# A change to a kernel

A Trainium2 kernel in raw Bass. Each change is traced through the code before it is run; then its result is given, and at the end why.

## The inputs

From the reference program:

~~~python
D_MODEL = 1024
BATCH = 1
SEQ = 512
DEPTH = 1
N_HEADS = 8
HEAD_DIM = 64
V_DIM = 2 * HEAD_DIM
ROPE_THETA = 10000.0
Q_BLOCK = 128
SSM_GROUP = 16
SSM_GROUPS = 32
SSM_WIDTH = SSM_GROUP * SSM_GROUPS
SSM_STATE = 64
DT_MIN = 0.001
DT_MAX = 0.1
D_FF = 2816
CONV_WIDTH = 3
EPS = 1e-6
QK_COLS = N_HEADS * 2 * HEAD_DIM
V_COLS = N_HEADS * V_DIM
GATE_COLS = 2 * D_MODEL
IN_COLS = 2 * QK_COLS + V_COLS + SSM_WIDTH + GATE_COLS
N_ATTN_HEADS = 8
ATTN_WIDTH = N_ATTN_HEADS * HEAD_DIM
DILATED_PATTERNS = ((128, 1), (512, 4), (2048, 16))
SPAN = 128
MAX_DILATION = 16
PAD_MULT = MAX_DILATION * SPAN
LRU_WIDTH = D_MODEL // 2
N_LRU_BLOCKS = 8
LRU_BLOCK = LRU_WIDTH // N_LRU_BLOCKS
CONV_WIDTH_2 = 4
LRU_C = 8.0
MIX_WIDTH = ATTN_WIDTH + LRU_WIDTH
IN_WIDTH = 3 * ATTN_WIDTH + 2 * LRU_WIDTH
D_FF_2 = 4 * D_MODEL
NORM_EPS = 1e-6
_drawn_inputs = setup_inputs
def setup_inputs(seed=0):
    out = dict(first_inputs(seed))
    for name, value in second_inputs(seed + 1).items():
        if name != "x":
            out[name + "_2"] = value
    return out
def setup_inputs(seed=0):
    import zlib
    import numpy as np
    out = dict(_drawn_inputs(seed))
    spreads = {}
    factors = {'q_norm_gain': 4.401,
     'k_norm_gain': 5.575,
     'lambda_q1': 64.0,
     'subln_gain': 3.762,
     'ssm_a_re': 64.0,
     'ssm_a_im': 32.296,
     'ssm_log_dt': 34.336,
     'ssm_b_re': 45.744,
     'ssm_b_im': 46.008,
     'ssm_c_re': 45.88,
     'ssm_c_im': 45.752,
     'b_glu': 49.986,
     'norm2_gain': 3.644,
     'conv_b': 3.052,
     'b_rgate_2': 64.0,
     'b_igate_2': 64.0,
     'mix_norm_pre_2': 7.285,
     'mix_norm_post_2': 8.0,
     'mlp_norm_pre_2': 8.0,
     'mlp_norm_post_2': 8.0,
     'conv_b_2': 8.0}
    for name, (base, spread) in spreads.items():
        noise = np.random.default_rng([zlib.crc32(name.encode()), seed]).standard_normal(out[name].shape)
        drawn = base * np.exp(spread * noise) if base else spread * noise
        out[name] = __import__('jax').numpy.asarray(drawn.astype(out[name].dtype))
    for name, factor in factors.items():
        out[name] = (out[name] * factor).astype(out[name].dtype)
    return out
~~~

## The kernel

This version passes the check below. Parts that the changes do not touch are left out, as marked.

~~~python
from contextlib import ExitStack
import concourse.bass as bass
from concourse import mybir
P = 128
T = 512
D = 1024
KT = D // P
HEADS = 8
QB = T // P
FF1 = 2816 // P
FF2 = 4096 // P
SSM_T = 512 // P
LANE_T = 2048 // P
PAIRS = 4
LRU_T = 512 // P
CHUNK = 8
STEP = 8
NCH = T // STEP
GRP = 16
EPS = 1e-6
LAM_INIT = 0.8 - 0.6
# ... lines 22 to 28 stand in the diff
    return FIRST_ADDS + sum(KT - 1 if i in SPLIT_SUMS else KT - 2 for i in range(2, n))
SMALL = 221312
F32 = mybir.dt.float32
F32R = mybir.dt.float32r
BF16 = mybir.dt.bfloat16
ALU = mybir.AluOpType
ACT = mybir.ActivationFunctionType
AX = mybir.AxisListType
C_ID, C_ONES, C_BLK, C_MULT, C_EPS, C_EPS64, C_HPI, C_ROT = 0, 128, 256, 384, 896, 897, 898, 900
# ... lines 38 to 42 left out
for _n, _w in (("norm1", 8), ("norm2", 8), ("mix_pre", 8), ("mix_post", 8), ("mlp_pre", 8), ("mlp_post", 8),
# ... lines 44 to 51 left out
def ffn_order(tiles):
    n = len(chunks_of(tiles))
    out = [("up", 0)]
    for c in range(1, n):
        out += [("up", c), ("down", c - 1)]
    return out + [("down", n - 1)]
GATES_FIRST, GATES_LAST = (8, 9, 10, 11, 12, 13, 14, 15, 0, 1, 2, 3), (4, 5, 6, 7)
def unit_order():
# ... lines 60 to 65 left out
    for kind, c in ffn_order(FF1):
# ... lines 67 to 74 left out
    for kind, c in ffn_order(FF2):
# ... lines 76 to 78 left out
UNITS = unit_order()
UNIT = {name: n for n, name in enumerate(UNITS)}
TILE = {}
# ... lines 82 to 89 left out
        TILE[_n] = _o
# ... lines 91 to 108 left out
def aux_order():
    x, y, s = [("stat", 1), "lam", "kt"], [], []
# ... lines 111 to 131 left out
    x += [("stat", 2), ("stat", 3)]
    for t in range(LRU_T):
        x.append(("rg", t))
        y.append(("ig", t))
    for j in range(PAIRS + 1):
        if j > 0:
            for i in (0, 2):
                s += [("p", j - 1, i), ("p", j - 1, i + 1), ("t2", j - 1, i), ("t2", j - 1, i + 1)]
# ... lines 140 to 146 stand in the diff
XUSE, YUSE, SUSE = ({name: n for n, name in enumerate(names)} for names in aux_order())
def build(nc, weights, x_dram, consts, rope, masks, params, ssm_b, ssm_c, lru_w, out):
    with ExitStack() as ctx:
        def sb(name, shape, dt=F32, scope=ctx):
            return scope.enter_context(nc.sbuf_tensor(name, shape, dt))
        def sem(name):
            return ctx.enter_context(nc.semaphore(name))
        w_raw = sb("w_raw", [P, RING, KT, P])
        w_hi = sb("w_hi", [P, RING, KT, P], F32R)
        w_lo = sb("w_lo", [P, RING, KT, P], F32R)
        x_hi = sb("x_hi", [P, KT, T], F32R)
        x_lo = sb("x_lo", [P, KT, T], F32R)
        hid = sb("hid", [P, KT, T])
# ... lines 160 to 162 left out
        nrm, sqr = pairs[:, 0:2], pairs[:, 2:4]
        rstd = sb("rstd", [P, T])
# ... lines 165 to 172 left out
        cst, msk, prm, lam_t, lcf, soft, blocks, gain_swapped, both = small()
# ... lines 174 to 215 left out
        acc = sb("acc", [P, KT, T])
# ... lines 217 to 231 left out
        with ExitStack() as s:
            act2_hi = sb("act2_hi", [P, 2, CHUNK, T], F32R, scope=s)
            act2_lo = sb("act2_lo", [P, 2, CHUNK, T], F32R, scope=s)
            rel = sb("rel", [P, T], scope=s)
            rstd_sq = sb("rstd_sq", [P, T], scope=s)
            nrm_t = sb("nrm_t", [P, T], scope=s)
        sq_sum = {n: rstd_sq if n == 5 else rstd for n in range(1, 7)}
# ... lines 239 to 275 left out
        pg = [psum(f"pg{b}", [P, T]) for b in range(2)]
        px, py = psum("px", [P, T]), psum("py", [P, T])
        ps = [psum(f"ps{b}", [P, 2, T]) for b in range(2)]
        w_landed = [sem(f"w_landed{s}") for s in range(RING)]
        hi_done = sem("hi_done")
        lo_in = [sem(f"lo_in{s}") for s in range(RING)]
        tile_done = sem("tile_done")
        pg_free = [sem(f"pg_free{b}") for b in range(2)]
        px_full, px_free = sem("px_full"), sem("px_free")
        py_full, py_free = sem("py_full"), sem("py_free")
        ps_full, ps_free = sem("ps_full"), [sem(f"ps_free{b}") for b in range(2)]
        src_done, xhi_done, xlo_done = sem("src_done"), sem("xhi_done"), sem("xlo_done")
        x_landed = [sem(f"x_landed{n}") for n in range(4)]
        m_landed = sem("m_landed")
        c_landed, p_landed, s_landed, r_landed, l_landed, x2_landed = (
            sem(n) for n in ("c_landed", "p_landed", "s_landed", "r_landed", "l_landed", "x2_landed"))
        stored = sem("stored")
        sum_high, sum_low = sem("sum_high"), sem("sum_low")
        sq_done, sq_read, rstd_ready = sem("sq_done"), sem("sq_read"), sem("rstd_ready")
        both_made, h5_read = sem("both_made"), sem("h5_read")
        lane_act, lane_dve, lam_dve = sem("lane_act"), sem("lane_dve"), sem("lam_dve")
        e_made, g_made, scanned, states, toep_zero, kt_made = (
            sem(n) for n in ("e_made", "g_made", "scanned", "states", "toep_zero", "kt_made"))
        u_out, u_in, k_out, k_in = (sem(n) for n in ("u_out", "u_in", "k_out", "k_in"))
        swapped = [sem("swapped_k"), sem("swapped_q")]
        ones_made, lo_first, hi_second = sem("ones_made"), sem("lo_first"), sem("hi_second")
        sums_low, blocks_made = [sem("k_low"), sem("q_low"), sem("o_low")], sem("blocks_made")
        gelu_done, gate_done = sem("gelu_done"), sem("gate_done")
        act_c, dve_c = sem("act_c"), sem("dve_c")
# ... lines 305 to 311 stand in the diff
        ones = cst[:, C_ONES:C_ONES + P]
        block_ones = cst[:, C_BLK:C_BLK + P]
        mult = cst[:, C_MULT:C_MULT + T]
        ident_b = msk[:, M_ID:M_ID + P]
        def par(name, i=0):
            a, w = PARAMS[name]
            return prm[:, a + i:a + i + 1]
        def pars(name):
            a, w = PARAMS[name]
            return prm[:, a:a + w]
        def cc(i):
            return cst[:, i:i + 1]
        def lows(u):
            return 16 * (u // RING + (u % RING > 0))
        def evacuated(eng, name):
            eng.wait_ge(pg_free[TILE[name] % 2], TILE[name] // 2 + 1)
        def px_read(eng, name):
            eng.wait_ge(px_free, XUSE[name] + 1)
        def py_read(eng, name):
            eng.wait_ge(py_free, YUSE[name] + 1)
        def ps_read(eng, name):
            eng.wait_ge(ps_free[SUSE[name] % 2], SUSE[name] // 2 + 1)
# ... lines 334 to 340 stand in the diff
            for n in range(4):
                sp.dma_start(hid[:, 2 * n:2 * n + 2], x_dram[:, 2 * n:2 * n + 2]).then_inc(x_landed[n], 16)
            def weights_to(u):
                sp.dma_start(w_raw[:, u], weights[u].rearrange("p (k m) -> p k m", k=KT)).then_inc(w_landed[u], 16)
            sp.dma_start(prm[:], params).then_inc(p_landed, 16)
            weights_to(0)
            weights_to(1)
            sp.dma_start(cst[:], consts[:, 0:C_ROT]).then_inc(c_landed, 16)
            weights_to(2)
            weights_to(3)
            sp.dma_start(msk_raw, masks).then_inc(m_landed, 16)
            sp.dma_start(b_in[:], ssm_b).then_inc(s_landed, 16)
            sp.dma_start(c_in[:], ssm_c).then_inc(s_landed, 16)
            def next_weights(u):
                if u == RING:
                    sp.wait_ge(lo_first, 1)
                else:
                    sp.wait_ge(lo_in[u % RING], lows(u - RING))
                sp.dma_start(w_raw[:, u % RING], weights[u].rearrange("p (k m) -> p k m", k=KT))\
                    .then_inc(w_landed[u % RING], 16)
            for u in range(RING, 2 * RING):
                next_weights(u)
            for t in range(SSM_T):
                evacuated(sp, ("u", t))
                sp.dma_start(u_dram.rearrange("g i s c -> (g i) (s c)")[P * t:P * t + P], hid[:, t]).then_inc(u_out, 16)
                if t < 3:
                    next_weights(2 * RING + t)
            sp.wait_ge(u_out, 16 * SSM_T)
            for r in range(STEP):
                sp.dma_start(u_rows[GRP * r:GRP * r + GRP], u_dram[:, :, STEP - 1 - r, :].rearrange("g i c -> i g c"))\
                    .then_inc(u_in, 16)
            for u in range(2 * RING + 3, 16):
                next_weights(u)
            sp.wait_ge(kt_made, 1)
            sp.dma_start(k_dram.rearrange("(s j) i m -> (j i) s m", j=STEP), kt).then_inc(k_out, 16)
            sp.wait_ge(toep_zero, 1)
            sp.wait_ge(k_out, 16)
            for r in range(STEP):
                sp.dma_start(toep[GRP * r:GRP * r + GRP, :, GRP * (STEP - 1 - r):P],
                             k_dram[:, :, 0:GRP * (r + 1)].rearrange("g i m -> i g m")).then_inc(k_in, 16)
            def weights_range(first, end):
                inner, outer = -(-first // RING), end // RING
                for u in range(first, inner * RING):
                    next_weights(u)
                with sp.Fori(inner, outer) as r:
                    for s in range(RING):
                        sp.wait_ge(lo_in[s], r * 16 if s > 0 else r * 16 - 16)
                        sp.dma_start(w_raw[:, s], weights[r * RING + s].rearrange("p (k m) -> p k m", k=KT))\
                            .then_inc(w_landed[s], 16)
                for u in range(outer * RING, end):
                    next_weights(u)
            def swap_halves(h, name, n):
                evacuated(sp, (name, h))
                if h > 0:
                    sp.wait_ge(roped, 2 * h + n - 1)
                for b in range(0, P, 64):
                    sp.dma_start(kq_rot[b:b + 32, n], kq_raw[b + 32:b + 64, n]).then_inc(swapped[n], 16)
                    sp.dma_start(kq_rot[b + 32:b + 64, n], kq_raw[b:b + 32, n]).then_inc(swapped[n], 16)
            sent = 16
            for h in range(HEADS):
                for n, name in enumerate(("k", "q")):
                    for u in range(sent, UNIT[(name, h)] + 2 * RING - 1):
                        next_weights(u)
# ... lines 404 to 416 stand in the diff
                pool.wait_ge(hi_done, u + 1)
                pool.dma_start(w_lo[:, s], w_raw[:, s], accum_op=ALU.add).then_inc(lo_in[s], 16)
            for v in range(1, 11):
                lo(v, v % RING)
            ps_read(pool, (("er", 1), 0))
            ps_read(pool, (("er", 1), 1))
# ... lines 423 to 428 stand in the diff
                s, bank = u % RING, pg[o % 2]
                if u == 0:
                    pe.wait_ge(lo_first, 1)
                else:
                    pe.wait_ge(lo_in[s], lows(u))
                if o >= 2:
                    pe.wait_ge(pg_free[o % 2], o // 2)
                ks = list(ks)
                for n, k in enumerate(ks):
# ... lines 438 to 441 left out
                    wh, wl = w_hi[:, s, off + k, :], w_lo[:, s, off + k, :]
                    pe.matmul(bank[:], wh, xh(k), start=n == 0, stop=False)
                    pe.matmul(bank[:], wh, xl(k), start=False, stop=False)
                    last = pe.matmul(bank[:], wl, xh(k), start=False, stop=n == len(ks) - 1)
                last.then_inc(tile_done, 1)
            def named(name, xh, xl, **kw):
                tile(UNIT[name], TILE[name], xh, xl, **kw)
            def first_pair():
                def low(k):
                    return pe.matmul(pg[1][:], w_lo[:, 1, k, :], x_hi[:, k], start=False, stop=k == KT - 1)
                pe.wait_ge(lo_first, 1)
                for k in range(KT):
                    pe.wait_ge(xlo_done, SPLIT["norm1"] + k + 1)
                    pe.matmul(pg[0][:], w_hi[:, 0, k, :], x_hi[:, k], start=k == 0, stop=False)
                    pe.matmul(pg[0][:], w_hi[:, 0, k, :], x_lo[:, k], start=False, stop=False)
                    last = pe.matmul(pg[0][:], w_lo[:, 0, k, :], x_hi[:, k], start=False, stop=k == KT - 1)
                    if k == KT - 1:
                        last.then_inc(tile_done, 1)
                    if k == 0:
                        pe.wait_ge(hi_second, 1)
                    pe.matmul(pg[1][:], w_hi[:, 1, k, :], x_hi[:, k], start=k == 0, stop=False)
                    pe.matmul(pg[1][:], w_hi[:, 1, k, :], x_lo[:, k], start=False, stop=False)
                    if k == 5:
                        pe.wait_ge(lo_in[1], lows(1))
# ... lines 466 to 471 left out
                last.then_inc(tile_done, 1)
# ... lines 473 to 475 left out
            def x_use(name):
                if XUSE[name] > 0:
                    pe.wait_ge(px_free, XUSE[name])
# ... lines 479 to 486 left out
            def statistic(n, between=None):
                x_use(("stat", n))
                if n in SPLIT_SUMS:
                    pe.wait_ge(sum_low, SPLIT_SUMS.index(n) + 1)
                    pe.matmul(px[:], blocks[:, 0], pairs_r[:, 2], start=True, stop=False)
                    pe.matmul(px[:], blocks[:, 0], pairs_r[:, 3], start=False, stop=True).then_inc(px_full, 1)
                    return
                pe.wait_ge(sq_read, adds_until(n) + KT - 2)
                pe.matmul(px[:], ones, sq_sum[n][:], start=True, stop=False)
                if between is not None:
                    between()
                pe.wait_ge(sq_done, KT * n)
                pe.matmul(px[:], ones, sqr[:, (KT - 1) % 2], start=False, stop=True).then_inc(px_full, 1)
            pe.wait_ge(ones_made, 1)
            for k in range(FIRST_ON_PE):
                pe.wait_ge(sq_done, k + 1)
                pe.matmul(px[:], ones_first, sq_first[:, k], start=k == 0, stop=False)
            pe.wait_ge(sq_read, FIRST_ADDS)
            pe.matmul(px[:], ones_first, sq_sum[1][:], start=False, stop=False)
            pe.wait_ge(sq_done, KT)
            pe.matmul(px[:], ones_first, sq_first[:, KT - 1], start=False, stop=True).then_inc(px_full, 1)
# ... lines 508 to 510 left out
            pe.matmul(px[:, 0:2], ones, lam_t[:, 0:2], start=True, stop=True).then_inc(px_full, 1)
# ... lines 512 to 538 left out
            def kernels():
# ... lines 540 to 547 left out
                last.then_inc(px_full, 1)
# ... lines 549 to 597 left out
            def o_sums(h):
                y_use(("ssq_o", h))
                if h == HEADS - 1:
                    pe.wait_ge(o_sq, HEADS)
                    pe.matmul(py[:], ones, nrm[:, 0], start=True, stop=True).then_inc(py_full, 1)
                else:
                    pe.wait_ge(sums_low[2], h + 1)
                    pe.matmul(py[:], blocks[:, 0], sq_hi[2], start=True, stop=False)
                    pe.matmul(py[:], blocks[:, 0], sq_lo[:, 2], start=False, stop=True).then_inc(py_full, 1)
            def kq_sums(h, name, n):
# ... lines 608 to 610 left out
                pe.matmul(px[:], blocks[:, 1], sq_lo[:, n], start=False, stop=True).then_inc(px_full, 1)
# ... lines 612 to 629 left out
            for h in range(1, HEADS + 2):
# ... lines 631 to 641 left out
                if attends:
# ... lines 643 to 646 left out
                    last.then_inc(px_full, 1)
# ... lines 648 to 685 left out
            def early(i, part, bank, xh, xl, ahead_of=None):
                s = UNIT[("ff", i)] % RING
                for k in range(KT):
                    if ahead_of is not None:
                        ahead_of(k)
                    if i == 0:
                        pe.wait_ge(xlo_done, SPLIT["early"] + 2 * k + part + 1)
                    wh, wl = w_hi[:, s, k, :], w_lo[:, s, k, :]
                    pe.matmul(bank, wh, xh[:, k], start=k == 0, stop=False)
                    pe.matmul(bank, wh, xl[:, k], start=False, stop=False)
                    last = pe.matmul(bank, wl, xh[:, k], start=False, stop=k == KT - 1)
                return last
            def inside(n):
                return lambda k: statistic(n) if k == 6 else None
            def first_two():
                for i in range(2):
                    name = ("ff", i)
                    pe.wait_ge(lo_in[UNIT[name] % RING], lows(UNIT[name]))
                    pe.wait_ge(pg_free[TILE[name] % 2], TILE[name] // 2)
                    last = early(i, 0, pg[TILE[name] % 2][:], x_hi, x_lo,
                                 lambda k: statistic(4) if i == 0 and k == 3 else None)
                last.then_inc(h5_read, 1)
# ... lines 708 to 713 stand in the diff
                    a, b = chunks_of(tiles)[c]
                    if kind == "up":
                        begin = 2 if stat_n == 6 and a == 0 else a
                        for i in range(begin, b):
                            for n, up in enumerate(ups):
                                first = a == 0 and i == begin and n == 0
                                named((up, i), XH, XL, first_split=SPLIT[split_in] if first else None,
                                      ahead_of=inside(2) if first and stat_n == 3 else None)
                            if stat_n == 6 and i == KT + 3:
# ... lines 723 to 728 stand in the diff
            def lru_gate(t):
                for c, (bank, use, full, name) in enumerate(((px, x_use, px_full, "rg"), (py, y_use, py_full, "ig"))):
                    use((name, t))
                    if c == 0:
                        pe.wait_ge(xc_done, 3 * t + 3)
                        pe.wait_ge(l_landed, 16)
                    pe.matmul(bank[:], lru_b[:, c, t], xc[:, t], start=True, stop=True).then_inc(full, 1)
# ... lines 736 to 739 left out
            def scores2(j, i):
                bank, w = s_use(("p", j, i)), P * (i + 1)
                for c in range(2):
                    r = slice(64 * c, 64 * c + 64)
# ... lines 744 to 747 left out
            def turn2(j, i):
                bank = s_use(("t2", j, i))
                pe.wait_ge(combed, 4 * (HEADS + j) + i + 1)
                for c in range(2):
                    for b in range(i + 1):
                        last = pe.transpose(bank[:, c, P * b:P * b + P], pr2[:, i % 2, c, P * b:P * b + P], ident)
                last.then_inc(ps_full, 1)
            def values2(j, i):
# ... lines 756 to 758 left out
                for b in range(i + 1):
                    for c in range(2):
                        r = slice(64 * c, 64 * c + 64)
                        last = pe.matmul(py[r, P * i:P * i + P], vv2[:, b, r], pt2[i % 2][:, c, b, :],
# ... lines 763 to 765 left out
            def value_turns(j):
# ... lines 767 to 770 left out
                last.then_inc(px_full, 1)
            for j in range(PAIRS + 1):
# ... lines 773 to 779 left out
                if g >= 0:
                    evacuated(pe, ("k2", g))
                    evacuated(pe, ("q2", g))
# ... lines 783 to 797 left out
                if g >= 0:
                    px_read(pe, ("vt2", g))
# ... lines 800 to 807 left out
                    values2(g, 3)
                if 0 < j < PAIRS:
                    value_turns(j)
            M2H, M2L = model(mx2_hi, mx2_lo)
            def last_pair(k):
                if k >= 4:
                    pe.wait_ge(xlo_done, SPLIT["rec"] + k - 3)
                if k == 3:
# ... lines 816 to 839 stand in the diff
            def put(ins, s):
                ins.then_inc(s, 1)
                sent[s.name] = sent.get(s.name, 0) + 1
                return sent[s.name]
            def hi(u):
                if u >= len(UNITS):
                    return
                s = u % RING
                act.wait_ge(w_landed[s], 16 * (u // RING + 1))
                if u >= RING:
                    act.wait_ge(tile_done, TILES_AFTER[u - RING])
                act.activation(w_hi[:, s], w_raw[:, s], ACT.Copy)
                put(act.activation(w_lo[:, s], w_raw[:, s], ACT.Copy, scale=-1.0), hi_done)
            def ahead(name):
                hi(UNIT[name] + RING - 1)
            def done(name):
                act.wait_ge(tile_done, TILE[name] + 1)
                return pg[TILE[name] % 2][:]
            def free(ins, name):
                ins.then_inc(pg_free[TILE[name] % 2], 1)
            def px_ready(name):
                act.wait_ge(px_full, XUSE[name] + 1)
            def py_ready(name):
                act.wait_ge(py_full, YUSE[name] + 1)
            def split_hi(group, k, dst, src):
                act.wait_ge(src_done, SRC[group] + k + 1)
                put(act.activation(dst, src, ACT.Copy), xhi_done)
            def square(n, k, src):
                if k >= 2:
                    act.wait_ge(sq_read, adds_until(n) + max(1, k - 2))
                elif n > 1:
                    act.wait_ge(px_full, XUSE[("stat", n - 1)] + 1)
                put(act.activation(sqr[:, k % 2], src, ACT.Square), sq_done)
            def high_of_sum(n):
                act.wait_ge(sq_read, adds_until(n + 1))
                put(act.activation(pairs_r[:, 2], sq_sum[n][:], ACT.Copy), sum_high)
            def ln_and_exp():
                act.preload_act_table_set("natural_log_exp_and_others")
            def inverse_root(n, dst, power=-0.5):
                if n == 5:
                    ln_and_exp()
                px_ready(("stat", n))
                act.activation(dst[:], px[:], ACT.Ln, bias=soft[:, 0, 0:1] if n == 1 else cc(C_EPS), scale=1.0 / D).then_inc(px_free, 1)
                px_read(act, ("stat", n))
                put(act.activation(dst[:], dst[:], ACT.Exp, scale=power), rstd_ready)
# ... lines 885 to 899 left out
            for k in range(KT):
# ... lines 901 to 908 left out
                if k == 4:
                    act.wait_ge(c_landed, 16)
                    px_ready("lam")
                    act.activation(lam_t[:, 2:4], px[:, 0:2], ACT.Exp).then_inc(px_free, 1)
# ... lines 913 to 927 left out
            act.activation(blocks[:, 1], block_ones, ACT.Copy).then_inc(blocks_made, 1)
# ... lines 929 to 931 left out
            for n, g in enumerate(GATES_FIRST):
# ... lines 933 to 939 left out
                if n == 4:
                    px_ready("kt")
                    act.activation(rstd[:], px[:], ACT.Copy).then_inc(px_free, 1)
# ... lines 943 to 986 left out
            def head_root(use, n, eps, scale, ready):
                if use[0] == "ssq_o":
                    py_ready(use)
                    act.activation(kq_rs[:, n], py[:], ACT.Ln, bias=cc(eps), scale=scale).then_inc(py_free, 1)
                    py_read(act, use)
                else:
                    px_ready(use)
                    act.activation(kq_rs[:, n], px[:], ACT.Ln, bias=cc(eps), scale=scale).then_inc(px_free, 1)
# ... lines 995 to 1025 left out
            for h in range(1, HEADS + 2):
# ... lines 1027 to 1035 left out
                if attends:
                    px_ready(("vt", g))
                    act.activation(vv[:, g % 2], px[:].rearrange("p (j d) -> p j d", d=P), ACT.Copy).then_inc(px_free, 1)
# ... lines 1039 to 1044 left out
                if h >= 2:
                    py_ready(("pv", h - 2))
                    put(act.activation(sq_hi[2] if h <= HEADS else nrm[:, 0], py[:], ACT.Square), o_sq)
                    act.activation(hid[:, h - 2], py[:], ACT.Copy).then_inc(py_free, 1)
# ... lines 1049 to 1079 left out
            for m in range(KT):
                ahead(("attn", m))
                if m >= 2:
                    if m == 2:
                        act.wait_ge(xlo_done, SPLIT["o"] + KT)
                    act.dma_start(hid[:, m - 2], x_dram[:, m - 2]).then_inc(x2_landed, 16)
                split_hi("mix", m, mix_hi[:, m], mix(m))
                if m >= KT - 2:
                    act.dma_start(hid[:, m], x_dram[:, m]).then_inc(x2_landed, 16)
# ... lines 1089 to 1097 left out
            order = ffn_order(FF1)
            for kind, c in order:
                a, b = chunks_of(FF1)[c]
                if kind == "up":
                    if c >= 2:
                        act.wait_ge(tile_done, TILE[("down", c - 2, KT - 1)] + 1)
                    for i in range(a, b):
                        ahead(("fgate", i))
                        evacuated(act, ("fgate", i))
                        if i >= 2:
                            act.wait_ge(src_done, SRC["act"] + i - 1)
                        put(act.activation(cnv[:, i % 2, 0], cu[:, 0], ACT.Identity, bias=par("cb", i),
                                           scale=par("cw", 88 + i)), cnv_act)
# ... lines 1111 to 1114 left out
                        put(act.activation(cnv[:, i % 2, 1], cu[:, 1], ACT.Identity, bias=par("cb", FF1 + i),
                                           scale=par("cw", 88 + FF1 + i)), cnv_act)
# ... lines 1117 to 1132 left out
            def lru_gate(t):
                px_ready(("rg", t))
                act.activation(ra[:, t], px[:], ACT.Sigmoid, bias=par("b_r", t)).then_inc(px_free, 1)
                py_ready(("ig", t))
                act.activation(ii[:, t], py[:], ACT.Sigmoid, bias=par("b_i", t)).then_inc(py_free, 1)
            for t in range(LRU_T):
                ahead(("xr", t))
                evacuated(act, ("xr", t))
                put(act.activation(xc[:, t], sqr[:, t % 2], ACT.Identity, bias=par("cb2", t),
                                   scale=par("cw2", 12 + t)), xc_act)
# ... lines 1143 to 1154 left out
            def values2(j):
                px_ready(("vt2", j))
                act.activation(vv2[:], px[:].rearrange("p (b d) -> p b d", d=P), ACT.Copy).then_inc(px_free, 1)
# ... lines 1158 to 1198 left out
            act.wait_ge(tile_done, TILE[("gr", 3)] + 1)
            for m in range(KT):
                ahead(("out2", m))
                put(act.activation(x_hi[:, m], hid[:, m], ACT.Copy, scale=par("mlp_pre", m)), xhi_done)
                a = done(("out2", m))
                square(4, m, a)
                put(act.activation(a5_hi[:, m], a, ACT.Copy, scale=both[:, m:m + 1]), xhi_done)
                free(act.activation(acc[:, m], a, ACT.Copy), ("out2", m))
            inverse_root(4, rstd)
            ahead(("ff", 0))
            act.wait_ge(h5_read, 1)
            for k in range(KT):
                act.wait_ge(res_done, k + 1)
                put(act.activation(x_hi[:, k], hid[:, k], ACT.Copy, scale=par("mlp_pre", k)), xhi_done)
            order = ffn_order(FF2)
            for kind, c in order:
                a, b = chunks_of(FF2)[c]
                if kind == "up":
                    if c >= 2:
                        act.wait_ge(tile_done, TILE[("down2", c - 2, KT - 1)] + 1)
                    for i in range(a, b):
                        if i > 0:
                            ahead(("ff", i))
                        if i >= 2:
                            a_ff = done(("ff", i))
                            act.wait_ge(src_done, SRC["act2"] + i)
                            free(act.activation(rel[:], a_ff, ACT.Relu), ("ff", i))
                        split_hi("act2", i, act2_hi[:, c % 2, i - a], nrm[:, i % 2])
                        if 0 <= i - 2 < KT:
                            square(5, i - 2, hid[:, i - 2])
                        if i == KT + 2:
                            high_of_sum(5)
                        if i == KT + 4:
                            inverse_root(5, rstd_sq, -1.0)
                else:
                    if (kind, c) == order[-1]:
                        ln_and_exp()
                    for m in range(KT):
# ... lines 1237 to 1249 stand in the diff
            def put(ins, s):
                ins.then_inc(s, 1)
                sent[s.name] = sent.get(s.name, 0) + 1
                dve.wait_ge(s, sent[s.name])
            def link(ins):
                put(ins, dve_c)
            def done(name):
                dve.wait_ge(tile_done, TILE[name] + 1)
                return pg[TILE[name] % 2][:]
            def free(ins, name):
                ins.then_inc(pg_free[TILE[name] % 2], 1)
                evacuated(dve, name)
            def tt_(out_, a, b, op=ALU.mult):
                return dve.tensor_tensor(out_, a, b, op)
            def stt(out_, a, s, b, op0=ALU.mult, op1=ALU.mult):
                return dve.scalar_tensor_tensor(out_, a, s, b, op0, op1)
# ... lines 1266 to 1270 left out
            def root_ready(n):
                dve.wait_ge(rstd_ready, n)
            def add_squares(n, k):
                if 1 <= k < (KT if n in SPLIT_SUMS else KT - 1):
                    dve.wait_ge(sq_done, KT * (n - 1) + k + 1)
                    put(tt_(sq_sum[n][:], sqr[:, 0] if k == 1 else sq_sum[n][:], sqr[:, k % 2], ALU.add), sq_read)
            def low_of_sum(n):
                dve.wait_ge(sum_high, SPLIT_SUMS.index(n) + 1)
                put(tt_(pairs_r[:, 3], sq_sum[n][:], pairs_r[:, 2].bitcast(F32), ALU.subtract), sum_low)
            def scaled(group, m, gain, n, last=KT - 1):
                put(ts(nrm[:, m % 2], hid[:, m], par(gain, m), ALU.mult), src_done)
                for k in ([m - 1] if m > 0 else []) + ([m] if m == last else []):
                    if k == last:
                        low_of_sum(n)
                    split_lo(SPLIT[group] + k, x_lo[:, k], nrm[:, k % 2], x_hi[:, k])
            dve.memset(ones_first, 1.0).then_inc(ones_made, 1)
            dve.memset(soft[:, 0, 0:1], EPS).then_inc(ones_made, 1)
            for k in range(FIRST_ON_PE + 1, KT - 1):
                dve.wait_ge(sq_done, k + 1)
# ... lines 1290 to 1309 left out
            dve.tensor_tensor(w_lo[:, 0], w_raw[:, 0], w_hi[:, 0].bitcast(F32), ALU.subtract).then_inc(lo_first, 1)
# ... lines 1311 to 1618 left out
            def product(i):
                dve.wait_ge(silu_done, i + 1)
                put(tt_(hsrc[:, i % 2], cnv[:, i % 2, 0], cnv[:, i % 2, 1]), src_done)
            order = ffn_order(FF1)
# ... lines 1623 to 1695 left out
            for j in range(1, PAIRS + 1):
# ... lines 1697 to 1728 left out
                for t in GR_AT[j]:
                    split_lo(SPLIT["rec"] + t, mx2_lo[:, 4 + t], nrm[:, t % 2], mx2_hi[:, 4 + t])
                if g >= 0:
                    dve.wait_ge(pv2_hi, g + 1)
                    tt_(mx2_lo[:, g], py[:], mx2_hi[:, g].bitcast(F32), ALU.subtract).then_inc(py_free, 1)
                    py_read(dve, ("pv2", g))
            def gained_lo(n, dst, src, gain, hi_):
                dve.wait_ge(xhi_done, n + 1)
                put(stt(dst, src, gain, hi_.bitcast(F32), ALU.mult, ALU.subtract), xlo_done)
            for m in range(KT):
                gained_lo(SPLIT["early"] + 2 * m, x_lo[:, m], hid[:, m], par("mlp_pre", m), x_hi[:, m])
                add_squares(4, m)
                evacuated(dve, ("out2", m))
                gained_lo(SPLIT["early"] + 2 * m + 1, a5_lo[:, m], acc[:, m], both[:, m:m + 1], a5_hi[:, m])
            root_ready(4)
            def sum_of_two(i):
                h5_part = done(("ff", i))
                link(tt_(rel[:], ps[SUSE[("ffa", i)] % 2][:, 0], rstd[:]))
                free(tt_(rel[:], rel[:], h5_part, ALU.add), ("ff", i))
            def norm4_lo(k):
                gained_lo(SPLIT["norm4"] + k, x_lo[:, k], hid[:, k], par("mlp_pre", k), x_hi[:, k])
            for m in range(KT):
                link(stt(nrm_t[:], acc[:, m], par("mix_post", m), rstd[:]))
                put(tt_(hid[:, m], hid[:, m], nrm_t[:], ALU.add), res_done)
# ... lines 1753 to 1757 left out
            order = ffn_order(FF2)
            for kind, c in order:
                a, b = chunks_of(FF2)[c]
                if kind == "up":
                    for i in range(a, b):
                        if i == 1:
                            sum_of_two(1)
                        if i < 2:
                            put(stt(nrm[:, i % 2], rel[:], 0.0, rel[:], ALU.max, ALU.mult), src_done)
# ... lines 1767 to 1773 stand in the diff
                        if i == KT + 2:
# ... lines 1775 to 1793 stand in the diff
        return w[:, m * P:(m + 1) * P].reshape(-1, P, P).transpose(1, 0, 2)
    w_in, w_up, w_down = i["w_in"][0], i["w_up"][0], i["w_down"][0]
    w_in2, f_in, f_out = i["w_in_2"][0], i["w_ff_in_2"][0], i["w_ff_out_2"][0]
    def piece(name):
        kind, n = name[0], name[1]
        if kind in ("glu", "ssm"):
            w = i["w_glu"][0] if kind == "glu" else i["w_ssm_proj"][0]
            return np.concatenate([tiles(w, 2 * n), tiles(w, 2 * n + 1)], axis=1)
        if kind in ("down", "down2"):
            a, b = chunks_of(FF1 if kind == "down" else FF2)[n]
            w = (w_down if kind == "down" else f_out)[a * P:b * P]
            return tiles(w, name[2])
        w, m = {"q": (w_in, n), "k": (w_in, 8 + n), "v": (w_in, 16 + n), "u": (w_in, 24 + n), "gate": (w_in, 28 + n),
                "attn": (i["w_attn_proj"][0], n), "out": (i["w_out"][0], n), "fgate": (w_up, n),
                "fval": (w_up, FF1 + n), "q2": (w_in2, n), "k2": (w_in2, 4 + n), "v2": (w_in2, 8 + n),
                "xr": (w_in2, 12 + n), "gr": (w_in2, 16 + n), "out2": (i["w_out_2"][0], n), "ff": (f_in, n)}[kind]
        return tiles(w, m)
    out = np.zeros((len(UNITS), P, KT * P), np.float32)
    for n, name in enumerate(UNITS):
# ... lines 1813 to 1815 left out
def _constants():
# ... lines 1817 to 1830 left out
    c[:, C_EPS], c[:, C_EPS64], c[:, C_HPI] = EPS, 64 * EPS, np.pi / 2
# ... lines 1832 to 1839 left out
def _parameters(i):
    import numpy as np
    def cols(a):
# ... lines 1843 to 1848 left out
    parts = {
# ... lines 1850 to 1852 left out
        "qg": cols(np.tile(i["q_norm_gain"][0], 2)), "kg": cols(np.tile(i["k_norm_gain"][0], 2)),
# ... lines 1854 to 1894 left out
~~~

## The check

Each version is built for the chip and then run in the instruction-level simulator with its race detector on. The run must end, and the outputs must be finite and agree with the reference within bounds. A version can fail by a data race, a semaphore race, a deadlock, NaN or inf, wrong values, a read of memory that it has not written, or a refusal by the build. The simulator fills memory that was never written with NaN and refuses most reads of bytes that still belong to an earlier tile.

## Change 1, to the kernel above

~~~diff
--- before.py
+++ after.py
@@ -22,7 +22,8 @@
 TWO_PI = 6.283185307179586
 RING = 4
 BIG = 12582912.0
-ON_PE = 6
+ON_PE, ON_POOL, HALF = 4, 3, T // 2
+FIN_ORDER = (0, 4, 1, 5, 2, 6, 3, 7)
 FIRST_ON_PE, FIRST_ADDS = 3, 3
 SPLIT_SUMS = (2, 3, 5)
 def adds_until(n):
@@ -140,7 +141,7 @@
             y.append(("pv2", j - 1))
         if j < PAIRS:
             x.append(("vt2", j))
-    x += [("stat", n) for n in (4, 5, 6)]
+    x += [("stat", 4), ("stat", 5), ("half", 0), ("half", 1)]
     s += [("ffa", 0), ("ffa", 1)]
     return x, y, s
 EXPS = {name: n for n, name in enumerate(u for u in aux_order()[2] if u[0] in ("s", "p"))}
@@ -305,7 +306,7 @@
         roped, maxed, combed, o_sq, o_done = (sem(n) for n in ("roped", "maxed", "combed", "o_sq", "o_done"))
         rs_k, rs_q, rs_o = sem("rs_k"), sem("rs_q"), sem("rs_o")
         cnv_act, silu_done, res_done = sem("cnv_act"), sem("silu_done"), sem("res_done")
-        fin_mul, fin_pe, fin_act, fin_done = sem("fin_mul"), sem("fin_pe"), sem("fin_act"), sem("fin_done")
+        fin_mul, fin_pe, fin_act, fin_pool, fin_done = (sem(n) for n in ("fin_mul", "fin_pe", "fin_act", "fin_pool", "fin_done"))
         xc_act, xc_done, la_done, tt_dve, tt_act, lru_h = (sem(n) for n in ("xc_act", "xc_done", "la_done", "tt_dve", "tt_act", "lru_h"))
         pv2_hi, cnv_done, gelu2_done, acc_done = sem("pv2_hi"), sem("cnv_done"), sem("gelu2_done"), sem("acc_done")
         ident = cst[:, C_ID:C_ID + P]
@@ -334,7 +335,8 @@
         def ps_ready(eng, name):
             eng.wait_ge(ps_full, SUSE[name] + 1)
             return ps[SUSE[name] % 2]
-        fin_banks = [ps[0][:, 0], ps[0][:, 1], ps[1][:, 0], ps[1][:, 1], py[:], pg[TILE[("down2", 3, 6)] % 2][:]]
+        fin_banks = [ps[0][:, 0], ps[0][:, 1], ps[1][:, 0], ps[1][:, 1]]
+        halves = [slice(0, HALF), slice(HALF, T)]
         block = ctx.enter_context(nc.Block())
         @block.sync
         def _(sp):
@@ -404,13 +406,16 @@
                     sent = UNIT[(name, h)] + 2 * RING - 1
                     swap_halves(h, name, n)
             weights_range(sent, len(UNITS))
-            for k in (0, 1, 2, 3, 6, 4, 7, 5):
-                if k < ON_PE:
-                    sp.wait_ge(fin_act, k + 1)
-                else:
-                    sp.wait_ge(fin_done, k - ON_PE + 1)
-                sp.dma_start(out[:, k], hid[:, k]).then_inc(stored, 16)
-            sp.wait_ge(stored, 16 * KT)
+            for half, cols in enumerate(halves):
+                for k in FIN_ORDER:
+                    if k < ON_PE:
+                        sp.wait_ge(fin_act, ON_PE * half + k + 1)
+                    elif k < ON_PE + ON_POOL:
+                        sp.wait_ge(fin_pool, ON_POOL * half + k - ON_PE + 1)
+                    else:
+                        sp.wait_ge(fin_done, half + 1)
+                    sp.dma_start(out[:, k, cols], hid[:, k, cols]).then_inc(stored, 16)
+            sp.wait_ge(stored, 16 * 2 * KT)
         @block.gpsimd
         def _(pool):
             def lo(u, s):
@@ -423,6 +428,10 @@
             pool.memset(toep[:], 0.0).then_inc(toep_zero, 1)
             for v in range(11, len(UNITS)):
                 lo(v, v % RING)
+            for half, cols in enumerate(halves):
+                for k in range(ON_PE, ON_PE + ON_POOL):
+                    pool.wait_ge(fin_mul, KT * half + FIN_ORDER.index(k) + 1)
+                    pool.tensor_tensor(hid[:, k, cols], hid[:, k, cols], acc[:, k, cols], ALU.add).then_inc(fin_pool, 1)
         @block.tensor
         def _(pe):
             def tile(u, o, xh, xl, first_split=None, ks=range(KT), off=0, ahead_of=None):
@@ -708,6 +717,29 @@
                 for i in range(2):
                     bank = s_use(("ffa", i))
                     early(i, 1, bank[:, 0], a5_hi, a5_lo).then_inc(tile_done, 1)
+            def last_sum(half, part):
+                cols = halves[half]
+                if part == 0:
+                    x_use(("half", half))
+                    pe.wait_ge(sq_read, adds_until(6) + KT - 2)
+                    pe.matmul(px[:, cols], ones, sq_sum[6][:, cols], start=True, stop=False)
+                else:
+                    pe.wait_ge(sq_done, KT * 5 + KT + half)
+                    pe.matmul(px[:, cols], ones, sqr[:, (KT - 1) % 2, cols], start=False, stop=True).then_inc(px_full, 1)
+            def last_unit(name):
+                s, bank = UNIT[name] % RING, pg[TILE[name] % 2]
+                pe.wait_ge(lo_in[s], lows(UNIT[name]))
+                pe.wait_ge(pg_free[TILE[name] % 2], TILE[name] // 2)
+                for half, cols in enumerate(halves):
+                    for k in range(KT):
+                        if half == 1 and k in (2, 4):
+                            last_sum(0, k // 2 - 1)
+                        wh, wl = w_hi[:, s, k, :], w_lo[:, s, k, :]
+                        xh, xl = act2_hi[:, 1, k, cols], act2_lo[:, 1, k, cols]
+                        pe.matmul(bank[:, cols], wh, xh, start=k == 0, stop=False)
+                        pe.matmul(bank[:, cols], wh, xl, start=False, stop=False)
+                        last = pe.matmul(bank[:, cols], wl, xh, start=False, stop=k == KT - 1)
+                    last.then_inc(tile_done, 1)
             def ffn(tiles, ups, down, split_in, split_act, hi, lo_, stat_n):
                 order = ffn_order(tiles)
                 for kind, c in order:
@@ -723,6 +755,9 @@
                                 statistic(5)
                     else:
                         for m in range(KT):
+                            if stat_n == 6 and (kind, c, m) == order[-1] + (KT - 1,):
+                                last_unit((down, c, m))
+                                continue
                             named((down, c, m), lambda k: hi[:, c % 2, k], lambda k: lo_[:, c % 2, k], ks=range(b - a),
                                   first_split=SPLIT[split_act] + a if m == 0 else None)
             ffn(FF1, ("fgate", "fval"), "down", "norm2", "act", act_hi, act_lo, 3)
@@ -816,24 +851,26 @@
                     py_read(pe, ("pv2", PAIRS - 1))
             for m in range(KT):
                 named(("out2", m), M2H, M2L, ks=(4, 5, 6, 7, 0, 1, 2, 3), ahead_of=last_pair if m == 0 else None)
-            def residual(k):
+            def residual(k, cols):
                 if k == 0:
                     pe.wait_ge(res_done, KT)
-                if k == ON_PE - 1:
-                    evacuated(pe, ("down2", 3, 6))
-                pe.matmul(fin_banks[k], ident, hid[:, k], start=True, stop=False)
-            def product(k):
-                pe.wait_ge(fin_mul, k + 1)
-                pe.matmul(fin_banks[k], ident, acc[:, k], start=False, stop=True).then_inc(fin_pe, 1)
+                pe.matmul(fin_banks[k][:, cols], ident, hid[:, k, cols], start=True, stop=False)
+            def product(k, half):
+                pe.wait_ge(fin_mul, KT * half + FIN_ORDER.index(k) + 1)
+                pe.matmul(fin_banks[k][:, halves[half]], ident, acc[:, k, halves[half]], start=False, stop=True).then_inc(fin_pe, 1)
             first_two()
             ffn(FF2, ("ff",), "down2", "norm4", "act2", act2_hi, act2_lo, 6)
-            statistic(6, lambda: [residual(k) for k in range(2)])
-            for k in range(2, ON_PE - 1):
-                residual(k)
+            last_sum(1, 0)
+            residual(0, halves[0])
+            last_sum(1, 1)
+            for k in range(1, ON_PE):
+                residual(k, halves[0])
             for k in range(ON_PE):
-                if k == 2:
-                    residual(ON_PE - 1)
-                product(k)
+                product(k, 0)
+            for k in range(ON_PE):
+                residual(k, halves[1])
+            for k in range(ON_PE):
+                product(k, 1)
         @block.scalar
         def _(act):
             sent = {}
@@ -1237,13 +1274,21 @@
                         ahead(("down2", c, m))
                         if c == 0:
                             free(act.activation(acc[:, m], done(("down2", c, m)), ACT.Copy), ("down2", c, m))
-                        if (kind, c) == order[-1]:
-                            act.wait_ge(acc_done, m + 1)
+                        if (kind, c) == order[-1] and m < KT - 1:
+                            evacuated(act, ("down2", c, m))
                             square(6, m, acc[:, m])
-            inverse_root(6, rstd)
-            for k in range(ON_PE):
-                act.wait_ge(fin_pe, k + 1)
-                act.activation(hid[:, k], fin_banks[k], ACT.Copy).then_inc(fin_act, 1)
+            for half, cols in enumerate(halves):
+                act.wait_ge(acc_done, half + 1)
+                act.wait_ge(sq_read, adds_until(6) + KT - 3)
+                put(act.activation(sqr[:, (KT - 1) % 2, cols], acc[:, KT - 1, cols], ACT.Square), sq_done)
+                px_ready(("half", half))
+                act.activation(rstd[:, cols], px[:, cols], ACT.Ln, bias=cc(C_EPS), scale=1.0 / D).then_inc(px_free, 1)
+                px_read(act, ("half", half))
+                put(act.activation(px[:, cols], rstd[:, cols], ACT.Exp, scale=-0.5), rstd_ready)
+            for half, cols in enumerate(halves):
+                for k in range(ON_PE):
+                    act.wait_ge(fin_pe, ON_PE * half + k + 1)
+                    act.activation(hid[:, k, cols], fin_banks[k][:, cols], ACT.Copy).then_inc(fin_act, 1)
         @block.vector
         def _(dve):
             sent = {}
@@ -1767,7 +1812,13 @@
                             dve.wait_ge(tile_done, TILE[("ff", 1)] + 1)
                         else:
                             evacuated(dve, ("ff", i))
-                            put(tt_(nrm[:, i % 2], rel[:], rel[:]), src_done)
+                            if c < 3:
+                                put(tt_(nrm[:, i % 2], rel[:], rel[:]), src_done)
+                            else:
+                                if i == a:
+                                    root_ready(5)
+                                link(tt_(nrm[:, i % 2], rel[:], rel[:]))
+                                put(tt_(nrm[:, i % 2], nrm[:, i % 2], rstd_sq[:]), src_done)
                         split_lo(SPLIT["act2"] + i, act2_lo[:, c % 2, i - a], nrm[:, i % 2], act2_hi[:, c % 2, i - a])
                         if 0 <= i - 2 < KT:
                             add_squares(5, i - 2)
@@ -1775,19 +1826,26 @@
                             low_of_sum(5)
                 elif c > 0:
                     for m in range(KT):
-                        if (kind, c) == order[-1]:
+                        if c == 3:
                             add_squares(6, m - 1)
                         evacuated(dve, ("down2", c - 1, m))
+                        if (c, m) == (3, KT - 1):
+                            continue
                         free(tt_(acc[:, m], acc[:, m], done(("down2", c, m)), ALU.add), ("down2", c, m))
-                        if (kind, c) == order[-1]:
-                            if m == 0:
-                                root_ready(5)
-                            put(tt_(acc[:, m], acc[:, m], rstd_sq[:]), acc_done)
-            root_ready(6)
-            for m in range(KT):
-                put(stt(acc[:, m], acc[:, m], par("mlp_post", m), rstd[:]), fin_mul)
-                if m >= ON_PE:
-                    put(tt_(hid[:, m], hid[:, m], acc[:, m], ALU.add), fin_done)
+                        if c == 2:
+                            link(tt_(acc[:, m], acc[:, m], rstd_sq[:]))
+            def last_tile(half):
+                name, cols = ("down2", 3, KT - 1), halves[half]
+                dve.wait_ge(tile_done, TILE[name] + 1 + half)
+                put(tt_(acc[:, KT - 1, cols], acc[:, KT - 1, cols], pg[TILE[name] % 2][:, cols], ALU.add), acc_done)
+            last_tile(0)
+            for half, cols in enumerate(halves):
+                root_ready(6 + half)
+                for n, k in enumerate(FIN_ORDER):
+                    put(stt(acc[:, k, cols], acc[:, k, cols], par("mlp_post", k), px[:, cols]), fin_mul)
+                    if (half, n) == (0, 0):
+                        last_tile(1)
+                put(tt_(hid[:, KT - 1, cols], hid[:, KT - 1, cols], acc[:, KT - 1, cols], ALU.add), fin_done)
 def _units(i):
     import numpy as np
     def tiles(w, m):
~~~

### Trace

1. The hunks, in the diff's order:
 - Constants: `ON_PE` 6 → 4, with new `ON_POOL` = 3, `HALF` = 256 and `FIN_ORDER`.
 - `aux_order`: the px use ("stat", 6) becomes ("half", 0) and ("half", 1).
 - Semaphores: `fin_pool` is added.
 - `fin_banks`: the four banks of `ps`; `halves` is added.
 - sync: 16 half stores. gpsimd: adds on `hid` tiles 4..6.
 - tensor: `last_sum`, `last_unit`, and residual/product by half. They touch `pg`, `px`, `ps`, `sqr`, `sq_sum[6]` and `tile_done`.
 - scalar: squares wait on `pg_free`; tile 7 is squared by half; Exp writes `px`.
 - vector: chunk 3 is scaled by `rstd_sq` before the down product, `acc` is scaled at c == 2, then come `last_tile` and the final loop by half.

2. Does the algebra survive the moved scale? `acc` holds chunks 0, 1 and 2 when `if c == 2: link(tt_(acc..., rstd_sq))` runs. Chunk 3 activations carry `rstd_sq` already, so the chunk 3 addition needs no factor. `rstd_sq` comes from `inverse_root(5, ...)` at i == 12, and DVE does `root_ready(5)` at the first i of chunk 3. By `ffn_order`, ("up", 3) precedes ("down", 2), so the c == 2 scale is covered too. Each dependent DVE pair is separated by `link`, `put` or `free`. The values agree.

3. Is the square count right? Add k = 1..6 for n = 6 comes from `add_squares(6, m - 1)` with m = 2..7, giving `adds_until(6) + 6`. `last_sum(half, 0)` waits for exactly that. `sq_done` stands at 40 after five norms. Squares 0..6 bring it to 47, half 0 of tile 7 to 48, half 1 to 49; the wait is 48 + half. The write of `sqr[:, 1]` for tile 7 waits for `adds_until(6) + 5`, meaning k = 5 was read. These match.

4. Could ACT read `acc[:, m]` early? `evacuated(act, ("down2", c, m))` waits for the DVE addition's `pg_free` increment, attached to that addition. No later write of `acc[:, m]` occurs until the final stt, which follows the roots. It closes.

5. Is there a cycle?
 - PE finishes half 0 of the last unit and raises `tile_done` to TILE + 1.
 - DVE `last_tile(0)` raises `acc_done` to 1.
 - ACT squares and raises `sq_done` to 48.
 - PE, at half 1 and k = 4, passes `last_sum(0, 1)`. ACT does Ln then Exp, so `rstd_ready` is 6.
 - DVE passes `root_ready(6)`, does one stt, then `last_tile(1)` waits for TILE + 2, which PE reaches without it.
 - `acc_done` = 2, `sq_done` = 49, `rstd_ready` = 7. No cycle appears.

6. Do the final semaphores fit? `fin_mul` reaches 8 then 16. Pool for k = 4 waits 2 (index 1), then 10. PE for k = 3 waits 7, then 15. `fin_act` counts 4 + 4, `fin_pool` 3 + 3, `fin_done` 1 + 1, and the store total is 16 × 16 = 256 as waited. Pool's operands are `hid` and `acc`, both SBUF fp32, so the ban on PSUM for GpSimd is respected. The final stt has one PSUM tensor, `px`.

7. Do `start=True` flags destroy an open group? By the Trainium skill's page on PSUM, such a matmul clears bits of the whole 2 KiB bank in the written quadrants. In `pg`, half 0 has its last product before half 1 starts. In `px`, half 0 closes at k = 4 and `last_sum(1, 0)` follows. In each `ps` bank, `product(k, 0)` precedes `residual(k, halves[1])`. No open sum is lost, and data in the other columns stays.

8. Can two engines be inside the last `pg` bank together? `pg` tiles are [128, 512] fp32, one bank of 2048 bytes; columns 0:256 and 256:512 share it on all four quadrants. At the end of half 0, `last.then_inc(tile_done, 1)` fires and PE goes straight to half 1: k = 0 and k = 1 write `bank[:, 256:512]`, six matmuls, with no wait. At k = 2 `last_sum(0, 0)` needs `px_free` and `sq_read`, both independent of `last_tile(0)`, so k = 2 and 3 follow too.

9. Meanwhile `last_tile(0)` waits only for `tile_done >= TILE + 1` and reads `pg[...][:, 0:256]`. The first PE wait that depends on this read's completion is `sq_done` 48 at k = 4. Twelve half 1 matmuls are therefore unordered against the VectorE read of that bank. The PSUM page says a TensorE write and a VectorE read in one bank and quadrant collide even at disjoint columns. This does not close. The bytes themselves are disjoint, so only a bank-level rule catches it.

10. Does `px` show the same? `px_free` for half 0 is attached to the Ln. PE's `x_use(("half", 1))` needs only that, and `last_sum(1, 0)` may write `px[:, 256:512]` while ACT's Exp writes `px[:, 0:256]`, or while DVE's stt reads it. `last_sum(1, 1)` does wait for `sq_done` 49, which follows the Exp on ACT, yet DVE's half 0 reads go on after `last_tile(1)`. For those reads nothing orders the bank.

11. In the `ps` banks, ACT copies `fin_banks[k][:, 0:256]` after `fin_pe` k + 1, while PE issues `residual(k, halves[1])` into the same bank with no wait on `fin_act`. That is a third shared-bank pair.

12. Forecast: counts, values and progress hold, and byte ranges are disjoint. The earliest fault is the last `pg` bank, read by VectorE for half 0 while TensorE writes half 1, followed by `px` and the `ps` banks. A PSUM bank conflict is the expected first report; the doubt is whether the detector judges by bank or by bytes.

Verdict before the run: it fails with a data race (chance of passing: 30 in 100).

### Result

The version failed with a data race.

~~~text
PsumBankConflict: PSUM bank conflict (core 0): DVE READ(pg1) and the earlier PE WRITE(pg1) both use PSUM bank 1, partitions 0-31, and nothing orders them: the earlier instruction is PE instruction #6266 and engine DVE is only synchronized with PE instructions through #6253.
Prior Instruction I-8077 :  PE Matmult out=[dt.float32@pg1_set+256:[[512, 128], [1, 256]]] in=[dt.float32r@act2_hi_set+5888:[[8192, 128], [1, 256]], dt.float32r@w_lo_set+1408:[[4096, 128], [1, 128]]] start_tensor_calc=False stop_tensor_calc=False tile_size=(128, 128) tile_position=(0, 0) 
Current Instruction I-13386 : DVE TensorTensor wait:S[tile_done]>=232 out=[dt.float32@acc_set+3584:[[4096, 128], [1, 256]]] in=[dt.float32@acc_set+3584:[[4096, 128], [1, 256]], dt.float32@pg1_set:[[512, 128], [1, 256]]] op=AluOpType.add  update:S[acc_done]++1
~~~

## Trying a fix

Steps 8 and 9 found it: PE #6266 is the w_lo product for k = 3 of half 1 (act2_hi +5888, pg1 +256), while I-13386 waits only for tile_done 232 and synchronizes through #6253. Here each half of the last unit gets its own bank. Steps 10 and 11 name the same slip in px and ps, mended here too.

~~~diff
--- before.py
+++ after.py
@@ -338,4 +338,6 @@
         fin_banks = [ps[0][:, 0], ps[0][:, 1], ps[1][:, 0], ps[1][:, 1]]
         halves = [slice(0, HALF), slice(HALF, T)]
+        last_banks = [pg[TILE[("down2", 3, KT - 1)] % 2], py]
+        root_banks = [px, pg[TILE[("down2", 3, KT - 2)] % 2]]
         block = ctx.enter_context(nc.Block())
         @block.sync
@@ -722,14 +724,17 @@
                 if part == 0:
                     x_use(("half", half))
+                    if half == 1:
+                        evacuated(pe, ("down2", 3, KT - 2))
                     pe.wait_ge(sq_read, adds_until(6) + KT - 2)
-                    pe.matmul(px[:, cols], ones, sq_sum[6][:, cols], start=True, stop=False)
+                    pe.matmul(root_banks[half][:, cols], ones, sq_sum[6][:, cols], start=True, stop=False)
                 else:
                     pe.wait_ge(sq_done, KT * 5 + KT + half)
-                    pe.matmul(px[:, cols], ones, sqr[:, (KT - 1) % 2, cols], start=False, stop=True).then_inc(px_full, 1)
+                    pe.matmul(root_banks[half][:, cols], ones, sqr[:, (KT - 1) % 2, cols], start=False, stop=True).then_inc(px_full, 1)
             def last_unit(name):
-                s, bank = UNIT[name] % RING, pg[TILE[name] % 2]
+                s = UNIT[name] % RING
                 pe.wait_ge(lo_in[s], lows(UNIT[name]))
                 pe.wait_ge(pg_free[TILE[name] % 2], TILE[name] // 2)
                 for half, cols in enumerate(halves):
+                    bank = last_banks[half]
                     for k in range(KT):
                         if half == 1 and k in (2, 4):
@@ -869,4 +874,5 @@
                 product(k, 0)
             for k in range(ON_PE):
+                pe.wait_ge(fin_act, k + 1)
                 residual(k, halves[1])
             for k in range(ON_PE):
@@ -1283,7 +1289,7 @@
                 put(act.activation(sqr[:, (KT - 1) % 2, cols], acc[:, KT - 1, cols], ACT.Square), sq_done)
                 px_ready(("half", half))
-                act.activation(rstd[:, cols], px[:, cols], ACT.Ln, bias=cc(C_EPS), scale=1.0 / D).then_inc(px_free, 1)
+                act.activation(rstd[:, cols], root_banks[half][:, cols], ACT.Ln, bias=cc(C_EPS), scale=1.0 / D).then_inc(px_free, 1)
                 px_read(act, ("half", half))
-                put(act.activation(px[:, cols], rstd[:, cols], ACT.Exp, scale=-0.5), rstd_ready)
+                put(act.activation(root_banks[half][:, cols], rstd[:, cols], ACT.Exp, scale=-0.5), rstd_ready)
             for half, cols in enumerate(halves):
                 for k in range(ON_PE):
@@ -1838,10 +1844,10 @@
                 name, cols = ("down2", 3, KT - 1), halves[half]
                 dve.wait_ge(tile_done, TILE[name] + 1 + half)
-                put(tt_(acc[:, KT - 1, cols], acc[:, KT - 1, cols], pg[TILE[name] % 2][:, cols], ALU.add), acc_done)
+                put(tt_(acc[:, KT - 1, cols], acc[:, KT - 1, cols], last_banks[half][:, cols], ALU.add), acc_done)
             last_tile(0)
             for half, cols in enumerate(halves):
                 root_ready(6 + half)
                 for n, k in enumerate(FIN_ORDER):
-                    put(stt(acc[:, k, cols], acc[:, k, cols], par("mlp_post", k), px[:, cols]), fin_mul)
+                    put(stt(acc[:, k, cols], acc[:, k, cols], par("mlp_post", k), root_banks[half][:, cols]), fin_mul)
                     if (half, n) == (0, 0):
                         last_tile(1)
~~~

Half 1 of the last unit moves to py, whose last reader PE has already awaited. The half 1 sum and root move to the other pg bank after its evacuation. Each ps bank is rewritten only after ACT's half 0 copy. Semaphore totals stay the same, and ACT's half 0 copies depend on no half 1 residual, so no cycle forms. The remaining risk is a hidden fault in omitted lines or in the stores. Chance of passing: 84 in 100.

The patched version passed the check.

The run confirms that the patched version passes the check; it was not run on a chip. The patch cures the fault: no bank is shared unordered by the halves. It gives up one overlap: each `residual(k, halves[1])` now follows ACT's half 0 copy from its bank. For `pg1` alone, a PE wait for `acc_done` 1 before half 1 would also order the pair. The `px` and `ps` hunks were not tested alone.

## Why change 1 failed

The deciding rule comes from the message and the Trainium skill's PSUM page: two engines must be ordered per bank and quadrant, even on disjoint columns. Before the change, each last tile raised `tile_done` only after all its columns, and each final bank was filled over all its columns and then copied once. A chip would be harmed where the accesses overlap: the page measures `PSUM_COLLISION`, status 1004 and wrong read data for this kind of pair.

The trace in hindsight. The forecast before the run was right, and steps 8 and 9 decided it. The result settles the doubt in step 12: the detector judges by bank.

The faults of steps 10 and 11 were not reached by the report. The patched version has neither. `root_banks` puts the second sum in the bank of `("down2", 3, KT - 2)`, after `evacuated`, and `residual(k, halves[1])` waits for `fin_act` k + 1.

To carry over. When a change splits a PSUM tile into column halves so that one engine reads or writes the first while another engine reads or writes the second, check the bank of each half, not the columns. Either the halves lie in different banks or a wait orders the two accesses.
